# A change to a kernel

A Trainium2 kernel in raw Bass. Each change is traced through the code before it is run; then its result is given, and at the end why.

## The inputs

From the reference program:

~~~python
D_MODEL = 1024
BATCH = 1
SEQ = 1024
DEPTH = 2
HEAD_DIM = 64
N_MIXERS = 4
HEADS_PER_MIXER = D_MODEL // (N_MIXERS * HEAD_DIM)
GROUP_WIDTH = HEADS_PER_MIXER * HEAD_DIM
MIX_WIDTH = N_MIXERS * GROUP_WIDTH
BLOCK = 128
NORM_EPS = 1e-6
MLA_Q_RANK = 192
MLA_KV_RANK = 128
MLA_NOPE = 32
MLA_ROPE = 32
MLA_V = HEAD_DIM
ROPE_BASE = 10000.0
DILATED_PAIRS = ((128, 1), (512, 4), (2048, 16))
DIL_ALIGN = BLOCK * 16
SWA_WINDOW = 128
SWA_KV_HEADS = 2
SWA_GROUP = HEADS_PER_MIXER // SWA_KV_HEADS
N_GROUPS = 4
EXPERTS_PER_GROUP = 8
N_EXPERTS = N_GROUPS * EXPERTS_PER_GROUP
TOP_K = 2
D_EXPERT = 256
EXPERT_BLOCK = 128
IN_SPLITS = (MLA_Q_RANK, MLA_KV_RANK, MLA_ROPE, 3 * GROUP_WIDTH, 3 * GROUP_WIDTH, HEADS_PER_MIXER, GROUP_WIDTH, 2 * SWA_KV_HEADS * HEAD_DIM)
IN_WIDTH = sum(IN_SPLITS)
kernel_name = 'hybrid_headgroup_mla_dilated_fox_swa_hmoe'
_drawn_inputs = setup_inputs
def setup_inputs(seed: int = 0) -> dict:
    key = jax.random.key(seed)
    ks = jax.random.split(key, 20)
    def nrm(k, shape, scale):
        return jax.random.normal(k, shape, jnp.float32) * scale
    def gain(k, shape):
        return 1.0 + 0.02 * jax.random.normal(k, shape, jnp.float32)
    H = HEADS_PER_MIXER
    return {
        'x': nrm(ks[0], (BATCH, SEQ, D_MODEL), 1.0),
        'norm1_g': gain(ks[1], (DEPTH, D_MODEL)),
        'w_in': nrm(ks[2], (DEPTH, D_MODEL, IN_WIDTH), D_MODEL ** -0.5),
        'mla_gcq': gain(ks[3], (DEPTH, MLA_Q_RANK)),
        'mla_gckv': gain(ks[4], (DEPTH, MLA_KV_RANK)),
        'mla_wuq': nrm(ks[5], (DEPTH, MLA_Q_RANK, H * (MLA_NOPE + MLA_ROPE)), MLA_Q_RANK ** -0.5),
        'mla_wukv': nrm(ks[6], (DEPTH, MLA_KV_RANK, H * (MLA_NOPE + MLA_V)), MLA_KV_RANK ** -0.5),
        'qk_gq': gain(ks[7], (DEPTH, N_MIXERS, HEAD_DIM)),
        'qk_gk': gain(ks[8], (DEPTH, N_MIXERS, HEAD_DIM)),
        'fox_bf': 2.0 + 0.5 * jax.random.normal(ks[9], (DEPTH, H), jnp.float32),
        'sink': nrm(ks[10], (DEPTH, H), 0.5),
        'w_o': nrm(ks[11], (DEPTH, MIX_WIDTH, D_MODEL), 0.5 * MIX_WIDTH ** -0.5),
        'norm2_g': gain(ks[12], (DEPTH, D_MODEL)),
        'w_rg': nrm(ks[13], (DEPTH, D_MODEL, N_GROUPS), D_MODEL ** -0.5),
        'b_rg': nrm(ks[14], (DEPTH, N_GROUPS), 0.01),
        'w_re': nrm(ks[15], (DEPTH, D_MODEL, N_EXPERTS), D_MODEL ** -0.5),
        'b_re': nrm(ks[16], (DEPTH, N_EXPERTS), 0.01),
        'w1': nrm(ks[17], (DEPTH, N_EXPERTS, D_MODEL, D_EXPERT), D_MODEL ** -0.5),
        'w3': nrm(ks[18], (DEPTH, N_EXPERTS, D_MODEL, D_EXPERT), D_MODEL ** -0.5),
        'w2': nrm(ks[19], (DEPTH, N_EXPERTS, D_EXPERT, D_MODEL), D_EXPERT ** -0.5),
    }
def setup_inputs(seed=0):
    import zlib
    import numpy as np
    out = dict(_drawn_inputs(seed))
    spreads = {}
    factors = {'norm1_g': 2.763,
     'mla_gcq': 6.918,
     'mla_gckv': 5.742,
     'qk_gq': 3.596,
     'qk_gk': 4.575,
     'sink': 8.0}
    for name, (base, spread) in spreads.items():
        noise = np.random.default_rng([zlib.crc32(name.encode()), seed]).standard_normal(out[name].shape)
        drawn = base * np.exp(spread * noise) if base else spread * noise
        out[name] = jnp.asarray(drawn.astype(out[name].dtype))
    for name, factor in factors.items():
        out[name] = (out[name] * factor).astype(out[name].dtype)
    return out
~~~

## The kernel

This version passes the check below. Parts that the changes do not touch are left out, as marked.

~~~python
import itertools
from contextlib import ExitStack
import concourse.bass as bass
from concourse import mybir
ALU = mybir.AluOpType
ACT = mybir.ActivationFunctionType
AX = mybir.AxisListType
F32 = mybir.dt.float32
I32 = mybir.dt.int32
U32 = mybir.dt.uint32
P = 128
EPS = 1e-6
NEG = -1e30
HD = 64
HEADS = 4
MIXERS = 4
# ... lines 17 to 24 left out
        self.sem, self.per_pass = sem, per_pass
    def at(self, done, k):
        return done * self.per_pass + k
def trunk(nc, ins, consts, scratch, out):
    x_in = ins["x"]
    _, SEQ, D = x_in.shape
    L = ins["w_in"].shape[0]
    NT = SEQ // P
    KT = D // P
    E = ins["w1"].shape[1]
# ... lines 35 to 37 left out
    R = NG + E
# ... lines 39 to 46 left out
    with ctx:
        def sb(name, shape, dt=F32):
            return ctx.enter_context(nc.sbuf_tensor(name, shape, dt))
        def counted(name, per_pass):
            return Signal(ctx.enter_context(nc.semaphore(name)), per_pass)
        r_proj = sb("r_proj", [P, NT * sum(widths)])
        r_win = sb("r_win", [P, KT * W1D])
        r_tile = sb("r_tile", [P, 8 * SEQ])
        bank_pairs = [ctx.enter_context(nc.psum_tensor(f"banks{b}", [P, 1024], F32)) for b in range(4)]
        banks = [bank_pairs[b // 2][:, 512 * (b % 2):512 * (b % 2) + 512] for b in range(8)]
        fixed = sb("fixed", [P, 5 * P + 2 * NT * (NROPE // 2) + 1 + 2 * NT + 2])
        ident, ones, upto, before = (fixed[:, n * P:(n + 1) * P] for n in range(4))
        iota = fixed[:, 4 * P:5 * P]
        after = itertools.accumulate((5 * P, NT * NROPE, 1, 2 * NT, 1, 1))
        cos_sin, pick, targets, key_col, expert_col = (fixed[:, a:b] for a, b in itertools.pairwise(after))
# ... lines 62 to 81 left out
        cum = sb("cum", [P, NT, HEADS])
# ... lines 83 to 89 left out
        s.NT = NT
        s.NG = NG
        s.R = R
# ... lines 93 to 95 left out
        s.r_win = r_win
# ... lines 97 to 107 left out
            def _(sp):
                def load_x(j):
                    sp.dma_start(r_tile[:, j * D:(j + 1) * D], x_f[j * P:(j + 1) * P]).then_inc(
                        project_sems.x[j].sem, 16)
                sp.dma_start(fixed[:, :], consts["fixed"]).then_inc(start_loads.sem, 16)
                load_x(0)
            @block.vector
            def _(dve):
                nc.vector.memset(eps[:, :], EPS)
                nc.vector.memset(gain_raw[:, :], 1.0)
                nc.vector.memset(gain_qk[:, :], 1.0)
                nc.vector.memset(gain_lat[:, :], 1.0)
                nc.vector.memset(junk[:, :], 0.0).then_inc(start_sets.sem, 1)
        s.project_sems = project_sems
        s.D = D
        s.E = E
        s.F = F
        s.PER = PER
        s.SEQ = SEQ
        s.bank_pairs = bank_pairs
# ... lines 128 to 132 left out
        s.before = before
        s.consts = consts
        s.cos_sin = cos_sin
        s.cum = cum
# ... lines 137 to 141 left out
        s.ident = ident
        s.iota = iota
# ... lines 144 to 146 left out
        s.pick = pick
# ... lines 148 to 150 left out
        s.r_proj = r_proj
# ... lines 152 to 175 left out
        for layer in range(L):
# ... lines 177 to 182 left out
            def _(sp):
                for w_in in project_sems.w_in:
                    sp.wait_ge(w_in.sem, 16 * L)
                sp.wait_ge(project_sems.small.sem, project_sems.small.at(L, 0))
class Shared:
    pass
def bcast(ap, shape):
    return ap.to_broadcast(shape)
# ... lines 191 to 218 left out
def load_w_in(sp, s, g, layer, chunks=range(len(CHUNKS))):
# ... lines 220 to 223 left out
    sig = s.counted
    NT = s.NT
# ... lines 226 to 238 left out
    g.mm = sig("projected", 6 * NT)
# ... lines 240 to 257 left out
    half = s.NT // 2
# ... lines 259 to 270 left out
def project(nc, s, g, layer, block):
    P_, NT, KT = P, s.NT, s.KT
    D = s.D
# ... lines 274 to 286 left out
    bk = s.banks
# ... lines 288 to 293 left out
    def blockfn(block):
        @block.sync
        def _(sp):
            if layer == 0:
                load_w_in(sp, s, g, 0, (0,))
                sp.dma_start(x_t[1], s.x_f[P:2 * P]).then_inc(g.x[1].sem, 16)
                load_w_in(sp, s, g, 0, range(1, len(CHUNKS)))
            sp.dma_start(w_l[:, 0:GW], ins["mla_wuq"][layer][0:128]).then_inc(g.wl.sem, 16)
            sp.dma_start(w_l[0:64, GW:2 * GW], ins["mla_wuq"][layer][128:192]).then_inc(g.wl.sem, 16)
            sp.dma_start(w_l[:, 2 * GW:2 * GW + 384], ins["mla_wukv"][layer]).then_inc(g.wl.sem, 16)
            for dst, src in late_tables(s, layer):
                sp.dma_start(dst, src).then_inc(g.late.sem, 16)
            for t in range(NT):
                j = t % 2
                if layer > 0:
                    sp.wait_ge(g.xa.sem, g.xa.at(layer - 1, 4 * (t + 1)))
                    sp.dma_start(s.out_f[t * P:(t + 1) * P], x_t[j]).then_inc(g.xs[j].sem, 16)
                if t + 2 < NT:
                    sp.wait_ge(g.uT.sem, g.uT.at(layer, 2 * (t + 1)))
                    if layer > 0:
                        load_y(sp, s, g, t + 2)
                        sp.wait_ge(g.xs[j].sem, g.xs[j].at(layer - 1, 16 * (t // 2 + 1)))
                    sp.dma_start(x_t[j], (s.x_f if layer == 0 else s.h_dram)[(t + 2) * P:(t + 3) * P]).then_inc(
                        g.x[j].sem, 16)
# ... lines 318 to 325 left out
            def tile(i, j, last):
                t = 2 * i + j
                def chunk(c):
                    n = 6 * j + c
                    b = n % 3
                    if layer == 0 or c < 2:
                        pe.wait_ge(g.w_in[c].sem, g.w_in[c].at(layer, 16))
                    if c == 0:
                        pe.wait_ge(g.uT.sem, g.uT.at(layer, 2 * t + 2))
                    prev = n - 3
                    reads = 7 * (prev // 6) + (prev % 6 + 1) + (1 if prev % 6 >= 4 else 0)
                    if n > 0:
                        pe.wait_ge(g.mo.sem, g.mo.at(layer, 14 * i + reads + 3))
                    for k in range(KT):
                        mm = pe.matmul(bk[b][:, 0:CHUNKS[c]], uT[j][:, k, :], w_ch[c][:, k, :],
                                       start=(k == 0), stop=(k == KT - 1))
                    mm.then_inc(g.mm.sem, 1)
                chunk(0)
                chunk(1)
                if not last:
                    transpose_x(i + (j + 1) // 2, (j + 1) % 2)
                chunk(2)
                chunk(3)
                pe.wait_ge(g.mo.sem, g.mo.at(layer, 7 * t + 4))
                for n, (a, b) in enumerate(((0, 128), (128, 192), (192, 320))):
                    mm = pe.transpose(bk[5][0:b - a, n * P:(n + 1) * P], lat[j][:, a:b], s.ident[:, :])
                mm.then_inc(g.lT.sem, 1)
                chunk(4)
                chunk(5)
                pe.wait_ge(g.lo.sem, g.lo.at(layer, 3 * t + 3))
                pe.wait_ge(g.wl.sem, layer * 48 + 48)
                pe.wait_ge(g.ao.sem, g.ao.at(layer, 4 * t + 1))
                pe.matmul(bk[6][:, 0:GW], latT[j][:, 0, :], w_l[:, 0:GW], start=True, stop=False)
                pe.matmul(bk[6][:, 0:GW], latT[j][0:64, 1, :], w_l[0:64, GW:2 * GW], start=False, stop=True)
                pe.matmul(bk[7][:, 0:384], latT[j][:, 2, :], w_l[:, 2 * GW:2 * GW + 384],
                          start=True, stop=True).then_inc(g.am.sem, 1)
# ... lines 362 to 369 left out
        def _(act):
# ... lines 371 to 384 left out
            def tile(i, j, last):
# ... lines 386 to 408 left out
                nc.scalar.activation(latT_flat[j][:, 192:320], lat[j][:, 192:320], ACT.Square, scale=128 ** -0.5,
                                     accum_out=s.rl[:, j, 0, 1:2]).then_inc(g.l_sq.sem, 1)
                act.wait_ge(g.l_sq.sem, g.l_sq.at(layer, 2 * t + 2))
                nc.scalar.activation(s.rl[:, j, 1, :], s.rl[:, j, 0, :], ACT.Sqrt,
                                     bias=s.eps[:, 0:1]).then_inc(g.l_rt.sem, 1)
# ... lines 414 to 424 left out
                for n in range(3):
                    q = 64 if n == 1 else P
                    nc.scalar.activation(latT[j][0:q, n, :], bk[5][0:q, n * P:(n + 1) * P], ACT.Copy,
                                         scale=s.gain_lat[0:q, n:n + 1]).then_inc(g.lo.sem, 1)
# ... lines 429 to 445 left out
        def _(dve):
# ... lines 447 to 473 left out
            def tile(i, j, last):
                t = 2 * i + j
                if not last:
                    evac_x(i + (j + 1) // 2, (j + 1) % 2)
                if layer > 0 and not (isinstance(i, int) and i == NT // 2 - 1):
                    add_rows(i + 1, j)
                if t > 0:
                    head_scales(g.hrt.at(layer, t), s.rs[:, t - 1, :])
                if last:
                    sum_squares(g.sq.at(layer, 4 * t + 1), s.ssq[:, t, 8:16], sqb[:, 512:1024])
                dve.wait_ge(g.l_rt.sem, g.l_rt.at(layer, t + 1))
                nc.vector.reciprocal(s.rl[:, j, 2, :], s.rl[:, j, 1, :]).then_inc(g.l_r.sem, 1)
                pa = pm[0][:, t, :]
                kva = bk[7][:, 0:384].rearrange("p (h c) -> p h c", h=HEADS)
                ka = pa[:, GW:2 * GW].rearrange("p (h c) -> p h c", h=HEADS)
                if last:
                    head_scales(g.hrt.at(layer, NT), s.rs[:, t, 8:16])
                dve.wait_ge(g.am.sem, g.am.at(layer, t + 1))
                dve.wait_ge(g.l_r.sem, g.l_r.at(layer, t + 1))
                nc.vector.tensor_scalar(pa[:, 0:GW], bk[6][:, 0:GW], s.rl[:, j, 2, 0:1], None,
                                        ALU.mult).then_inc(g.ao.sem, 1)
                nc.vector.tensor_scalar(ka[:, :, 0:NNOPE], kva[:, :, 0:NNOPE], s.rl[:, j, 2, 1:2], None,
                                        ALU.mult).then_inc(g.ao.sem, 1)
                nc.vector.tensor_scalar(pa[:, 2 * GW:3 * GW].rearrange("p (h c) -> p h c", h=HEADS),
                                        kva[:, :, NNOPE:NNOPE + HD], s.rl[:, j, 2, 1:2], None,
                                        ALU.mult).then_inc(g.ao.sem, 1)
                nc.vector.tensor_tensor(ka[:, :, NNOPE:HD],
                                        bcast(lat[j][:, 320:352].unsqueeze(1), [P, HEADS, NROPE]),
                                        bcast(s.ones[:, 0:NROPE].unsqueeze(1), [P, HEADS, NROPE]),
                                        ALU.mult).then_inc(g.ao.sem, 1)
                if not last:
                    sum_squares(g.sq.at(layer, 4 * t + 4), s.ssq[:, t, :], sqb)
# ... lines 506 to 527 left out
        def _(pool):
# ... lines 529 to 534 left out
            def scale(t, m):
# ... lines 536 to 578 left out
MIXER_OF = (1, 0, 2, 3)
# ... lines 580 to 584 left out
        self.qb, self.j = qb, j
        self.kb0 = max(0, qb - 1) if m == 3 else 0
        self.nb = qb + 1 - self.kb0
        self.nk = self.nb * P
        self.bank, self.at = bank, at
class Step:
    def __init__(self, i, pair, k, blocks, last):
        self.i, self.pair, self.k, self.last = i, pair, k, last
# ... lines 593 to 595 left out
        self.items, at = [], 0
        for n, qb in enumerate(blocks):
# ... lines 598 to 602 left out
        self.slot = i % 3
        self.groups = [(g, min(4, at - g)) for g in range(0, at, 4)]
def plan_steps(nt):
    steps = []
    for pair in range(PAIRS):
# ... lines 608 to 614 left out
def plan_ring(steps):
    ring = [("qk", (0, q), "va"[q % 2]) for q in range(4)]
    for st in steps:
# ... lines 618 to 623 left out
    ring.append(("norm", (PAIRS - 1, 1), "a"))
    return ring
def norm_at(st):
    out = []
    if st.k == 0 and st.pair > 0:
        out.append((st.pair - 1, 1))
    if st.k == 2:
# ... lines 631 to 637 stand in the diff
    if st.window:
        return [(st.pair + 1, 2 * st.k + n) for n in range(2)] if st.k < 2 else []
    return [(st.pair + 1, st.k)] if st.k < 4 else []
def attend_signals(s):
    sig = s.counted
    NT = s.NT
    steps = plan_steps(NT)
    ring = plan_ring(steps)
    n = len(steps)
# ... lines 647 to 652 stand in the diff
    g.wo = sig("w_o_loaded", 16)
    g.lg = sig("logits_done", n)
    g.mx = sig("logits_biased", sum(len(st.items) for st in steps))
    g.nf = sig("sink_floors", sum(len(st.items) for st in steps if st.window) // 2)
    g.ex = sig("weights_ready", sum(len(st.items) for st in steps))
    g.tp = sig("ring_filled", len(ring))
    g.ra = sig("ring_emptied_scalar", sum(who == "a" for _, _, who in ring))
    g.rv = sig("ring_emptied_vector", sum(who == "v" for _, _, who in ring))
    g.pv = sig("values_summed", n)
# ... lines 662 to 664 left out
    g.on = sig("heads_normalised", 2 * PAIRS)
    return g
def attend(nc, s, g, layer, block):
    NT, SEQ = s.NT, s.SEQ
    HALF = NT // 2
    bk, pm = s.banks, s.pm
    w = s.r_win
    steps = plan_steps(NT)
    ring = plan_ring(steps)
    ring_at = {(kind, key): n for n, (kind, key, _) in enumerate(ring)}
    def cut(at, n, count):
        return [w[:, at + j * n:at + (j + 1) * n] for j in range(count)]
    qT, kT = cut(2048, 1024, 2), cut(4096, 1024, 2)
    weights = cut(6144, 2048, 3)
    pT = cut(12288, 2048, 2)
    bias = cut(16384, 1024, 2)
    r_s = w[:, 18432:18944]
    small = w[:, 18944:19104].rearrange("p (a x j b) -> p a x j b", a=5, x=2, j=2)
    negmax, floor, den, sinkexp, rden = (small[:, n] for n in range(5))
    causal = s.w_lat[:, 0:SEQ]
    mixT = s.r_tile[:, :].rearrange("p (t k n) -> p k t n", t=NT, k=8)
# ... lines 686 to 691 stand in the diff
        if st.window:
            return bias[st.pair % 2][:, 2 * P * (x.j + 1) - x.nk:2 * P * (x.j + 1)]
        if st.m == 1:
            return dilated[st.pair % 2][x.j][:, SEQ - x.nk:SEQ]
        return causal[:, SEQ - x.nk:SEQ]
    def last_of(pair):
        return sum(st.pair <= pair for st in steps)
    def items_to(i):
        return sum(len(st.items) for st in steps[:i + 1])
    def step_of(pair, qb):
        return next(st for st in steps if st.pair == pair and qb in st.qbs)
    def emptied(n, who):
        return sum(w_ == who for _, _, w_ in ring[:n + 1])
    def wait_bank_empty(eng, n):
        who = ring[n][2]
        sem = g.ra if who == "a" else g.rv
        eng.wait_ge(sem.sem, sem.at(layer, emptied(n, who)))
    def ring_bank(kind, key):
        return bk[4 + ring_at[kind, key] % RING]
# ... lines 711 to 714 left out
    def _(sp):
        sp.wait_ge(gp.mm.sem, gp.mm.at(layer, 6 * NT - 5))
        for h in range(2):
            sp.dma_start(dilated[0][h], s.consts["dilated"][h]).then_inc(g.dil[0].sem, 16)
        sp.wait_ge(gp.mm.sem, gp.mm.at(layer, 6 * NT))
        for h in range(2):
            sp.dma_start(dilated[1][h], s.consts["dilated"][2 + h]).then_inc(g.dil[1].sem, 16)
        sp.wait_ge(gp.am.sem, gp.am.at(layer, NT))
# ... lines 723 to 730 stand in the diff
    @block.tensor
    def _(pe):
        def take(kind, key):
            n = ring_at[kind, key]
            if n >= RING:
                wait_bank_empty(pe, n - RING)
            return bk[4 + n % RING]
        def transpose_heads(pair, q):
# ... lines 739 to 741 left out
            bank = take("qk", (pair, q))
# ... lines 743 to 751 left out
            mm.then_inc(g.tp.sem, 1)
        def sum_fox():
            bank = take("fox", 0)
            pe.wait_ge(g.fxd.sem, g.fxd.at(layer, 3))
            ls = s.fox[:, 1]
            pe.matmul(bank[:, 0:NT * HEADS], s.upto[:, :], ls.rearrange("p t h -> p (t h)"),
                      start=True, stop=False)
            for t in range(NT - 1):
                left = NT - 1 - t
                mm = pe.matmul(bank[:, (t + 1) * HEADS:NT * HEADS], s.ones[:, :],
# ... lines 762 to 776 stand in the diff
            pe.wait_ge(g.rd.sem, g.rd.at(layer, 2 * pair + half + 1))
            for b in range(HALF):
                for j in range(2):
                    qb = HALF * half + b
                    mm = pe.matmul(bank[HD * j:HD * (j + 1), b * P:(b + 1) * P],
                                   bcast(rden[:, pair % 2, j, qb:qb + 1], [P, HD]), s.ident[:, :],
                                   start=True, stop=True)
            mm.then_inc(g.tp.sem, 1)
        def logits(st):
            x = st.pair % 2
            if st.k == 0:
# ... lines 788 to 795 stand in the diff
                two = st.items[2 * n:2 * n + 2]
                at, nk = two[0].kb0 * P, two[0].nk
                for c in range(0, nk, 512):
                    cw = min(512, nk - c)
                    for it in two:
# ... lines 801 to 813 stand in the diff
            ready = sum(it.at < at + count for it in st.items)
            pe.wait_ge(g.ex.sem, g.ex.at(layer, items_to(st.i - 1) + ready))
            bank = take("w", (st.i, n))
            for b in range(count):
                mm = pe.transpose(bank[:, b * P:(b + 1) * P],
                                  weights[st.slot][:, (at + b) * P:(at + b + 1) * P], s.ident[:, :])
            mm.then_inc(g.tp.sem, 1)
        def values(st):
            pe.wait_ge(g.ra.sem, g.ra.at(layer, groups_done(st.i, "a")))
            if len(st.groups) > 1:
                pe.wait_ge(g.rv.sem, g.rv.at(layer, groups_done(st.i, "v")))
            if st.qbs[0] % HALF == 0 and st.i > 0:
                pe.wait_ge(g.on.sem, g.on.at(layer, 2 * st.pair + st.qbs[0] // HALF))
            for n, qb in enumerate(st.qbs):
                two = st.items[2 * n:2 * n + 2]
# ... lines 829 to 836 left out
            mm.then_inc(g.pv.sem, 1)
# ... lines 838 to 845 left out
        for st in steps:
            if st.i + AHEAD < len(steps):
                logits(steps[st.i + AHEAD])
            for n in range(len(st.groups)):
                transpose_weights(st, n)
            if st.i > 0:
# ... lines 852 to 865 stand in the diff
        for q in (1, 3):
            a, half = q // 2, q % 2
            act.wait_ge(g.tp.sem, g.tp.at(layer, q + 1))
            nc.scalar.activation((qT, kT)[a][0][:, 512 * half:512 * half + 512], ring_bank("qk", (0, q)), ACT.Copy,
                                 scale=s.gain_qk[:, MIXERS * a + MIXER_OF[0]:MIXERS * a + MIXER_OF[0] + 1]).then_inc(
                                     g.ra.sem, 1)
        def forget_gates():
# ... lines 873 to 875 left out
            nc.scalar.activation(s.fox[:, 1], s.fox[:, 1], ACT.Exp, scale=-1.0).then_inc(g.fxa.sem, 1)
            act.wait_ge(g.fxa.sem, g.fxa.at(layer, 2))
            nc.scalar.activation(s.fox[:, 2], s.fox[:, 1], ACT.Ln, bias=s.ones[:, 0:1]).then_inc(g.fxa.sem, 1)
        def exponentials(st):
            x = st.pair % 2
            for n, it in enumerate(st.items):
                if st.window:
                    act.wait_ge(g.nf.sem, g.nf.at(layer, (items_to(st.i - 1) - items_to(last_of(5) - 1) + n) // 2 + 1))
                else:
                    act.wait_ge(g.mx.sem, g.mx.at(layer, items_to(st.i - 1) + n + 1))
                p = weights[st.slot][:, it.at * P:(it.at + it.nb) * P]
                top = (floor if st.window else negmax)[:, x, it.j, it.qb:it.qb + 1]
                nc.scalar.activation(p, p, ACT.Exp, bias=top, scale=-1.0,
                                     accum_out=den[:, x, it.j, it.qb:it.qb + 1]).then_inc(g.ex.sem, 1)
        def weights_out(st, n):
            at, count = st.groups[n]
            act.wait_ge(g.tp.sem, g.tp.at(layer, ring_at["w", (st.i, n)] + 1))
# ... lines 893 to 901 left out
        def sink_terms(x, half):
            b = slice(HALF * half, HALF * (half + 1))
            for j in range(2):
                h = 2 * x + j
                ins = nc.scalar.activation(sinkexp[:, x, j, b], floor[:, x, j, b], ACT.Exp,
                                           bias=s.sink_b[:, h:h + 1])
# ... lines 908 to 910 left out
        for st in steps:
# ... lines 912 to 923 left out
    @block.vector
    def _(dve):
        def heads_out(pair, q):
            a, half, m = q // 2, q % 2, MIXER_OF[pair // 2]
            dve.wait_ge(g.tp.sem, g.tp.at(layer, ring_at["qk", (pair, q)] + 1))
            nc.vector.tensor_scalar((qT, kT)[a][pair % 2][:, 512 * half:512 * half + 512],
# ... lines 930 to 943 stand in the diff
                dve.wait_ge(g.win[x].sem, g.win[x].at(layer, 32))
            dve.wait_ge(g.lg.sem, g.lg.at(layer, st.i + 1))
# ... lines 946 to 951 stand in the diff
                    out=weights[st.slot][:, it.at * P:(it.at + it.nb) * P],
                    in0=s.bank_pairs[it.j][:, at:at + it.nk], in1=tab(st, it), scale=1.0, scalar=3e38,
                    op0=ALU.add, op1=ALU.min,
                    accum_out=negmax[:, x, it.j, it.qb:it.qb + 1]).then_inc(g.mx.sem, 1)
                if st.window and it.j == 1:
                    dve.wait_ge(g.mx.sem, g.mx.at(layer, items_to(st.i - 1) + n + 1))
                    nc.vector.scalar_tensor_tensor(
                        out=floor[:, x, :, it.qb], in0=s.sink_b[:, 2 * x:2 * x + 2], scalar=-1.0,
                        in1=negmax[:, x, :, it.qb], op0=ALU.mult, op1=ALU.min).then_inc(g.nf.sem, 1)
        def weights_out(st, n):
            at, count = st.groups[n]
            dve.wait_ge(g.tp.sem, g.tp.at(layer, ring_at["w", (st.i, n)] + 1))
            if st.i >= 2:
                dve.wait_ge(g.pv.sem, g.pv.at(layer, st.i - 1))
            nc.vector.tensor_copy(pT[st.i % 2][:, at * P:(at + count) * P],
                                  ring_bank("w", (st.i, n))[:, 0:count * P]).then_inc(g.rv.sem, 1)
        def invert(pair, half):
            m, x = MIXER_OF[pair // 2], pair % 2
            b = slice(HALF * half, HALF * (half + 1))
            dve.wait_ge(g.ex.sem, g.ex.at(layer, items_to(step_of(pair, HALF * (half + 1) - 1).i)))
            if m == 3:
                dve.wait_ge(g.sk.sem, g.sk.at(layer, 2 * x + half + 1))
                nc.vector.tensor_tensor(den[:, x, :, b], den[:, x, :, b], sinkexp[:, x, :, b],
                                        ALU.add).then_inc(g.sa.sem, 1)
                dve.wait_ge(g.sa.sem, g.sa.at(layer, 2 * x + half + 1))
            nc.vector.reciprocal(rden[:, x, :, b], den[:, x, :, b]).then_inc(g.rd.sem, 1)
        def normalise(pair, half):
            dve.wait_ge(g.pv.sem, g.pv.at(layer, step_of(pair, HALF * (half + 1) - 1).i + 1))
# ... lines 980 to 988 left out
        def last_heads(step):
            if step == 0:
                dve.wait_ge(gp.mo.sem, gp.mo.at(layer, 7 * NT + 3))
                nc.vector.tensor_tensor(s.fox[:, 0], s.fg[:, :, :],
                                        bcast(s.fox_b[:, :].unsqueeze(1), [P, NT, HEADS]),
                                        ALU.add).then_inc(g.fxd.sem, 1)
# ... lines 995 to 997 left out
            elif step == 2:
# ... lines 999 to 1001 left out
                nc.vector.tensor_tensor(s.fox[:, 1], s.fox[:, 1], s.fox[:, 2], ALU.subtract).then_inc(g.fxd.sem, 1)
            elif step == FOX_AT:
                dve.wait_ge(g.tp.sem, g.tp.at(layer, ring_at["fox", 0] + 1))
                nc.vector.tensor_copy(cum, ring_bank("fox", 0)[:, 0:NT * HEADS].rearrange(
                    "p (t h) -> p t h", h=HEADS)).then_inc(g.rv.sem, 1)
# ... lines 1007 to 1009 left out
        for i in range(AHEAD):
            bias_and_max(steps[i])
        for st in steps:
            if st.i + AHEAD < len(steps):
                bias_and_max(steps[st.i + AHEAD])
            for pair, half in norm_at(st):
# ... lines 1016 to 1023 stand in the diff
                normalise(pair, half)
            last_heads(st.i)
# ... lines 1026 to 1030 left out
    with eng.Fori(peeled, n - 1) as i:
        body(i)
    body(n - 1)
# ... lines 1034 to 1040 stand in the diff
        self.pair = col % 3 == 2
# ... lines 1042 to 1056 stand in the diff
    NT, E = s.NT, s.E
    g = Shared()
    g.wr = sig("router_weights_loaded", 32)
# ... lines 1060 to 1078 left out
    g.kr = sig("key_steps", 1)
    g.rk = sig("rank_steps", RANK_STEPS)
    g.rd = sig("ranked_counts_out", 1)
    g.id = sig("expert_numbers_ready", 1)
# ... lines 1083 to 1087 left out
    units = plan_units(E)
# ... lines 1089 to 1095 left out
    g.gx = [sig(f"tokens_gathered{j}", 16 * even[j]) for j in range(2)]
# ... lines 1097 to 1099 left out
    g.to = sig("tokensT_ready", 2 * U)
# ... lines 1101 to 1105 left out
    g.ym = sig("expert_rows_done", U)
# ... lines 1107 to 1115 left out
    g.st = sig("output_stored", 16 * NT)
    return g
def weight_sets(s):
# ... lines 1119 to 1125 stand in the diff
    bk, pairs, ins = s.banks, s.bank_pairs, s.ins
    w = s.r_proj
    units = plan_units(E)
    U = len(units)
# ... lines 1130 to 1135 left out
    at = [12288]
    def take(n, dt=F32):
        at[0] += n
        assert at[0] <= 14848
        return w[:, at[0] - n:at[0]].bitcast(dt)
    w_r = take(KT * R).rearrange("p (k n) -> p k n", k=KT)
    gl, gm, em = (take(8 * NT).rearrange("p (t n) -> p t n", t=NT) for _ in range(3))
    lg, gi, ei = [take(E) for _ in range(2)], [take(8, U32) for _ in range(2)], [take(8, U32) for _ in range(2)]
# ... lines 1144 to 1155 left out
    key_row, keys, above, limits = (take(E) for _ in range(4))
    key, count_of, rank, limit = (take(1) for _ in range(4))
# ... lines 1158 to 1171 left out
    def rows(dram, t):
# ... lines 1173 to 1182 left out
    def load_x(eng, t):
# ... lines 1184 to 1187 left out
        eng.dma_start(x_t[t % 2], rows(src, t)).then_inc(g.x[t % 2].sem, 16)
    with nc.Block() as block:
        @block.sync
        def _(sp):
# ... lines 1192 to 1196 left out
                g.wr.sem, 16)
            if not last_layer:
                load_w_in(sp, s, s.project_sems, layer + 1, range(2))
# ... lines 1200 to 1207 stand in the diff
                        sp.dma_start(w13[c][:, n], ins[name][layer, e].rearrange("(p k) n -> p k n", k=KT)).then_inc(
                            g.w13[c].sem, 16)
                def load_w2(c, e):
                    sp.dma_start(w2[c], ins["w2"][layer, e].rearrange("(k p) n -> p k n", p=P)).then_inc(
                        g.w2[c].sem, 16)
                def following(n):
                    out = []
                    for c in units[n].sets:
                        u = next((u for u in units[n + 1:] if c in u.sets), None)
# ... lines 1217 to 1232 stand in the diff
                    if taken:
                        sp.wait_ge(g.hm.sem, g.hm.at(done, n + 1))
                    for c, e in taken:
                        load_w13(c, e)
                    if left:
                        sp.wait_ge(g.ym.sem, g.ym.at(done, n))
                    for c, e in left:
# ... lines 1240 to 1246 stand in the diff
                        wait_alone(sp, s, w_in.sem, w_in.at(done, 32))
                for j in range(2):
# ... lines 1249 to 1253 left out
            else:
                for t in range(NT):
                    for k in range(2):
                        sp.dma_start(yg[t][k], rows(s.y_dram, k * NT + t)).then_inc(g.yg[t].sem, 16)
                for t in range(NT):
                    sp.wait_ge(g.ad.sem, 2 * (t + 1))
                    sp.dma_start(rows(s.out_f, t), h_t[t]).then_inc(g.st.sem, 16)
                sp.wait_ge(g.st.sem, 16 * NT)
        @block.gpsimd
        def _(pool):
            pool.wait_ge(g.h.sem, g.h.at(layer, NT))
            for j in range(2):
                nc.gpsimd.memset(xg[j], 0.0).then_inc(g.xz.sem, 1)
            wait_alone(pool, s, g.hs.sem, g.hs.at(layer, 16 * NT))
            wait_alone(pool, s, g.xz.sem, 2 * (layer + 1))
            def gather(n):
                col = units[n].col
                nc.gpsimd.indirect_dma_start(
                    out=xg[n % 2], out_offset=None, in_=s.h_dram,
                    in_offset=bass.IndirectOffsetOnAxis(ap=slot_rows[:, col:col + 1], axis=0),
                    bounds_check=NT * P - 1, oob_is_err=False).then_inc(g.gx[n % 2].sem, 16)
            def scatter(n):
                col = E + units[n].col
                nc.gpsimd.indirect_dma_start(
                    out=s.y_dram, out_offset=bass.IndirectOffsetOnAxis(ap=slot_rows[:, col:col + 1], axis=0),
                    in_=y_t[n % 2], in_offset=None,
                    bounds_check=2 * NT * P - 1, oob_is_err=False).then_inc(g.ys[n % 2].sem, 16)
            with passes(pool):
                done = count(pool)
                wait_alone(pool, s, g.ix.sem, g.ix.at(done, 1) + layer)
                for n in range(U + 4):
                    if 2 <= n < U:
                        wait_alone(pool, s, g.xt.sem, g.xt.at(done, n - 1))
                    if n < U:
                        gather(n)
                    if n >= 4:
                        wait_alone(pool, s, g.ya.sem, g.ya.at(done, n - 3))
                        wait_alone(pool, s, g.yv.sem, g.yv.at(done, n - 3))
                        scatter(n - 4)
                next_round(pool)
        @block.tensor
        def _(pe):
# ... lines 1296 to 1459 left out
        def _(act):
# ... lines 1461 to 1463 left out
            def scale(t):
# ... lines 1465 to 1468 left out
                nc.scalar.activation(squares, h_t[t], ACT.Square, scale=D ** -0.5,
                                     accum_out=s.rx[:, t % 2, 0:1]).then_inc(g.sq.sem, 1)
                act.wait_ge(g.sq.sem, g.sq.at(layer, t + 1))
                nc.scalar.activation(s.rx[:, t % 2, 1:2], s.rx[:, t % 2, 0:1], ACT.Sqrt,
                                     bias=s.eps[:, 0:1]).then_inc(g.rt.sem, 1)
# ... lines 1474 to 1481 left out
            with passes(act):
                done = count(act)
                def first_half(n):
                    j, col = n % 2, units[n].col
# ... lines 1486 to 1488 left out
                    nc.scalar.activation(y_t[j][:, 0:512], bk[6][:, :], ACT.Copy,
                                         scale=slot_gates[:, col:col + 1]).then_inc(g.ya.sem, 1)
                act.wait_ge(g.sg.sem, g.sg.at(done, 1) + layer)
                for n in range(U):
                    j, col = n % 2, E + units[n].col
                    act.wait_ge(g.hm.sem, g.hm.at(done, n + 1))
                    nc.scalar.activation(sil[j], bk[2 + j][:, 0:F], ACT.Silu,
                                         scale=slot_gates[:, col:col + 1]).then_inc(g.sl.sem, 1)
# ... lines 1497 to 1504 left out
        def _(dve):
# ... lines 1506 to 1617 left out
            def rows_out(n):
                v.tensor_scalar(row_less, bk[0][:, 0:27], NT * P - SKIP, -float(NT * P), ALU.is_ge,
                                ALU.mult).then_inc(g.row.sem, 1)
                v.tensor_scalar(slot_rows[:, E:E + 27], bk[0][:, 0:27], SKIP, None, ALU.add)
                wait_alone(dve, s, g.row.sem, n)
                v.scalar_tensor_tensor(out=slot_rows[:, 0:27], in0=row_less, scalar=SKIP, in1=bk[0][:, 0:27],
                                       op0=ALU.add, op1=ALU.add).then_inc(g.ix.sem, 1)
            def gates_out():
                for c in range(2):
                    ins = v.tensor_copy(slot_gates[:, E * c:E * c + 27], bk[6][:, E * c:E * c + 27])
                ins.then_inc(g.sg.sem, 1)
            dve.wait_ge(s.project_sems.late.sem, s.project_sems.late.at(layer, 48))
# ... lines 1630 to 1638 stand in the diff
                h_tile(t)
                evac_hT(t)
                choose(t)
# ... lines 1642 to 1650 left out
            v.tensor_copy(ids[0:1, :], bk[4][0:1, 0:E]).then_inc(g.id.sem, 1)
            v.tensor_copy(limits, bk[4][:, 2 * E:3 * E])
            v.tensor_reduce(cnt[0:1, 0:1], bk[4][0:1, E:E + FULL], AX.X, ALU.max).then_inc(g.nr.sem, 1)
            dve.wait_ge(g.nr.sem, g.nr.at(layer, 1))
            v.scalar_tensor_tensor(out=cnt[0:1, 1:2], in0=bk[4][0:1, E + FULL:E + FULL + 1], scalar=2.0,
                                   in1=cnt[0:1, 0:1], op0=ALU.mult, op1=ALU.max).then_inc(g.nr.sem, 1)
            dve.wait_ge(g.nr.sem, g.nr.at(layer, 2))
            v.tensor_scalar(cnti[0:1, :], cnt[0:1, 1:2], float(P - 1), None, ALU.add).then_inc(g.nr.sem, 1)
# ... lines 1659 to 1663 left out
            v.tensor_tensor(slots_t[2 * E:P, :], bk[3][2 * E:P, 0:P], slots_t[2 * E:P, :], ALU.add).then_inc(
# ... lines 1665 to 1668 left out
            with passes(dve):
# ... lines 1670 to 1678 left out
                def second_half(n):
                    j, col = n % 2, units[n].col
# ... lines 1681 to 1708 left out
                for n in range(U):
                    j, col = n % 2, E + units[n].col
# ... lines 1711 to 1731 left out
            if last_layer:
                for t in range(NT):
                    dve.wait_ge(g.yg[t].sem, 32)
                    for k in range(2):
                        v.tensor_tensor(h_t[t], h_t[t], yg[t][k], ALU.add).then_inc(g.ad.sem, 1)
# ... lines 1737 to 1744 left out
def tables(seq, experts_n):
# ... lines 1746 to 1753 left out
    mult = sum(((dist >= 0) & (dist <= w) & (dist % dl == 0)).astype(np.float64)
               for w, dl in ((128, 1), (512, 4), (2048, 16)))
    dilated = [np.where(mult > 0, np.log(np.maximum(mult, 1)) - sl * dist, NEG) for sl in slopes[HEADS:]]
    near = p[:, None] + P - np.arange(2 * P)[None, :]
    window = [np.where((near >= 0) & (near < P), -sl * near, NEG) for sl in slopes[:HEADS]]
    f = np.float32
# ... lines 1760 to 1767 stand in the diff
    return {
        "fixed": np.concatenate([a.astype(f) for a in fixed], 1),
        "causal": np.where(dist >= 0, 0.0, BIG).astype(f),
        "dilated": -np.stack(dilated).astype(f), "window": -np.stack(window).astype(f),
# ... lines 1772 to 1795 left out
~~~

## The check

Each version is built for the chip and then run in the instruction-level simulator with its race detector on. The run must end, and the outputs must be finite and agree with the reference within bounds. A version can fail by a data race, a semaphore race, a deadlock, NaN or inf, wrong values, a read of memory that it has not written, or a refusal by the build. The simulator fills memory that was never written with NaN and refuses most reads of bytes that still belong to an earlier tile.

## Change 1, to the kernel above

~~~diff
--- before.py
+++ after.py
@@ -631,7 +631,7 @@
         out.append((st.pair, 0))
     return out
 def cum_at(st):
-    return [(st.pair + 1, st.k)] if (st.pair + 1) // 2 == 2 and st.k < 2 else []
+    return [(st.pair + 1, st.k // 2, st.k % 2)] if (st.pair + 1) // 2 == 2 and st.k < 4 else []
 def heads_at(st):
     if st.pair + 1 == PAIRS:
         return []
@@ -647,6 +647,8 @@
     g = Shared()
     g.fxd = sig("fox_vector_steps", 3)
     g.fxa = sig("fox_scalar_steps", 3)
+    g.cd = sig("forget_tables_ready", HEADS)
+    g.lw = sig("earlier_keys_biased", sum(it.qb > 0 for st in steps if st.m == 2 for it in st.items))
     g.causal = sig("causal_table_loaded", 16)
     g.dil = [sig(f"dilated_tables_loaded{j}", 32) for j in range(2)]
     g.win = [sig(f"window_tables_loaded{j}", 32) for j in range(2)]
@@ -686,6 +688,8 @@
     s.w_o = s.r_proj[:, 0:8192].rearrange("p (k n) -> p k n", k=8)
     cum = s.cum[:, :, :]
     dilated = [cut(0, 1024, 2), bias]
+    cum_keys = [cut(0, 1024, 2), [s.r_proj[:, 8192 + 1024 * j:9216 + 1024 * j] for j in range(2)]]
+    cum_diag = [bias, [s.r_proj[:, 10240 + 1024 * j:11264 + 1024 * j] for j in range(2)]]
     gp = s.project_sems
     O = bk[7]
     def tab(st, x):
@@ -723,8 +727,8 @@
         sp.dma_start(causal, s.consts["causal"]).then_inc(g.causal.sem, 16)
         sp.wait_ge(g.pv.sem, g.pv.at(layer, last_of(3)))
         sp.dma_start(s.w_o, s.ins["w_o"][layer].rearrange("(k p) n -> p k n", p=P)).then_inc(g.wo.sem, 16)
+        sp.wait_ge(g.mx.sem, g.mx.at(layer, items_to(last_of(4) - 1)))
         for x in range(2):
-            sp.wait_ge(g.lg.sem, g.lg.at(layer, last_of(4 + x)))
             for j in range(2):
                 sp.dma_start(bias[x][:, 2 * P * j:2 * P * (j + 1)], s.consts["window"][2 * x + j]).then_inc(
                     g.win[x].sem, 16)
@@ -762,15 +766,13 @@
                                bcast(ls[:, t:t + 1, :], [P, left, HEADS]),
                                start=False, stop=(t == NT - 2))
             mm.then_inc(g.tp.sem, 1)
-        def spread_cum(pair, half):
-            bank = take("cum", (pair, half))
+        def spread_cum(pair, j, half):
+            bank = take("cum", (pair, j, half))
             pe.wait_ge(g.rv.sem, g.rv.at(layer, emptied(ring_at["fox", 0], "v")))
+            h = 2 * (pair % 2) + j
             for t in range(4):
-                for j in range(2):
-                    h = 2 * (pair % 2) + j
-                    mm = pe.matmul(bank[HD * j:HD * (j + 1), t * P:(t + 1) * P],
-                                   bcast(cum[:, 4 * half + t, h:h + 1], [P, HD]), s.ident[:, :],
-                                   start=True, stop=True)
+                mm = pe.matmul(bank[:, t * P:(t + 1) * P], bcast(cum[:, 4 * half + t, h:h + 1], [P, P]),
+                               s.ident[:, :], start=True, stop=True)
             mm.then_inc(g.tp.sem, 1)
         def spread_norm(pair, half):
             bank = take("norm", (pair, half))
@@ -788,8 +790,6 @@
                 pe.wait_ge(g.rv.sem, g.rv.at(layer, emptied(ring_at["qk", (st.pair, 3)], "v")))
                 if st.i == 0:
                     pe.wait_ge(g.ra.sem, g.ra.at(layer, 2))
-                if st.m == 2:
-                    pe.wait_ge(g.rv.sem, g.rv.at(layer, emptied(ring_at["cum", (st.pair, 1)], "v")))
             if st.i > 0:
                 pe.wait_ge(g.mx.sem, g.mx.at(layer, items_to(st.i - 1)))
             for n, qb in enumerate(st.qbs):
@@ -801,13 +801,7 @@
                         rows = slice(HD * it.j, HD * (it.j + 1))
                         mm = pe.matmul(bk[2 * it.j + it.bank + c // 512][:, 0:cw],
                                        qT[x][rows, qb * P:(qb + 1) * P], kT[x][rows, at + c:at + c + cw],
-                                       start=True, stop=st.m != 2)
-                    if st.m == 2:
-                        for it in two:
-                            rows = slice(HD * it.j, HD * (it.j + 1))
-                            mm = pe.matmul(bk[2 * it.j + it.bank + c // 512][:, 0:cw],
-                                           bcast(s.pick[rows, :], [HD, P]), bias[x][rows, at + c:at + c + cw],
-                                           start=False, stop=True)
+                                       start=True, stop=True)
             mm.then_inc(g.lg.sem, 1)
         def transpose_weights(st, n):
             at, count = st.groups[n]
@@ -852,14 +846,24 @@
                 values(steps[st.i - 1])
             for pair, half in norm_at(st):
                 spread_norm(pair, half)
-            for pair, half in cum_at(st):
-                spread_cum(pair, half)
+            for key in cum_at(st):
+                spread_cum(*key)
             for pair, q in heads_at(st):
                 transpose_heads(pair, q)
             if st.i == FOX_AT:
                 sum_fox()
         values(steps[-1])
         spread_norm(PAIRS - 1, 1)
+    @block.gpsimd
+    def _(pool):
+        pool.wait_ge(g.causal.sem, g.causal.at(layer, 16))
+        for pair in range(4, 6):
+            for j in range(2):
+                pool.wait_ge(g.rv.sem, g.rv.at(layer, emptied(ring_at["cum", (pair, j, 1)], "v")))
+                nc.gpsimd.tensor_tensor(cum_diag[pair % 2][j].rearrange("p (t n) -> p t n", n=P),
+                                        cum_keys[pair % 2][j].rearrange("p (t n) -> p t n", n=P),
+                                        bcast(causal[:, SEQ - P:SEQ].unsqueeze(1), [P, NT, P]),
+                                        ALU.add).then_inc(g.cd.sem, 1)
     @block.scalar
     def _(act):
         act.wait_ge(gp.gq.sem, gp.gq.at(layer, 1))
@@ -930,14 +934,37 @@
                                     ring_bank("qk", (pair, q)),
                                     s.gain_qk[:, MIXERS * a + m:MIXERS * a + m + 1], None,
                                     ALU.mult).then_inc(g.rv.sem, 1)
-        def cum_out(pair, half):
-            dve.wait_ge(g.tp.sem, g.tp.at(layer, ring_at["cum", (pair, half)] + 1))
-            nc.vector.tensor_copy(bias[pair % 2][:, 512 * half:512 * half + 512],
-                                  ring_bank("cum", (pair, half))).then_inc(g.rv.sem, 1)
+        def cum_out(pair, j, half):
+            dve.wait_ge(g.tp.sem, g.tp.at(layer, ring_at["cum", (pair, j, half)] + 1))
+            if j + half == 0:
+                dve.wait_ge(g.pv.sem, g.pv.at(layer, last_of(1)))
+            nc.vector.tensor_copy(cum_keys[pair % 2][j][:, 512 * half:512 * half + 512],
+                                  ring_bank("cum", (pair, j, half))).then_inc(g.rv.sem, 1)
+        def forget_and_max(st):
+            x = st.pair % 2
+            lower = [it for it in st.items if it.qb > 0]
+            for it in lower:
+                at, nk = 512 * it.bank, it.nk - P
+                nc.vector.tensor_tensor_reduce(
+                    out=weights[st.slot][:, it.at * P:it.at * P + nk],
+                    in0=s.bank_pairs[it.j][:, at:at + nk], in1=cum_keys[x][it.j][:, 0:nk], scale=1.0, scalar=3e38,
+                    op0=ALU.add, op1=ALU.min, accum_out=floor[:, x, it.j, it.qb:it.qb + 1]).then_inc(g.lw.sem, 1)
+            if lower:
+                done = sum(it.qb > 0 for sp_ in steps[:st.i + 1] if sp_.m == 2 for it in sp_.items)
+                dve.wait_ge(g.lw.sem, g.lw.at(layer, done))
+            for it in st.items:
+                at, nk = 512 * it.bank, it.nk - P
+                nc.vector.tensor_tensor_reduce(
+                    out=weights[st.slot][:, it.at * P + nk:it.at * P + nk + P],
+                    in0=s.bank_pairs[it.j][:, at + nk:at + nk + P], in1=cum_diag[x][it.j][:, nk:nk + P], scale=1.0,
+                    scalar=floor[:, x, it.j, it.qb:it.qb + 1] if it.qb > 0 else 3e38,
+                    op0=ALU.add, op1=ALU.min, accum_out=negmax[:, x, it.j, it.qb:it.qb + 1]).then_inc(g.mx.sem, 1)
         def bias_and_max(st):
             x = st.pair % 2
             if st.k == 0 and st.m == 0:
                 dve.wait_ge(g.causal.sem, g.causal.at(layer, 16))
+            if st.k == 0 and st.m == 2:
+                dve.wait_ge(g.cd.sem, g.cd.at(layer, 2 * x + 2))
             if st.k == 0 and st.m == 1:
                 dve.wait_ge(g.dil[x].sem, g.dil[x].at(layer, 32))
             if st.k == 0 and st.window:
@@ -946,6 +973,9 @@
             if st.i >= 3:
                 last = ring_at["w", (st.i - 3, len(steps[st.i - 3].groups) - 1)]
                 dve.wait_ge(g.tp.sem, g.tp.at(layer, last + 1))
+            if st.m == 2:
+                forget_and_max(st)
+                return
             for n, it in enumerate(st.items):
                 at = 512 * it.bank
                 nc.vector.tensor_tensor_reduce(
@@ -1016,8 +1046,8 @@
                 invert(pair, half)
             for n in range(1, len(st.groups), 2):
                 weights_out(st, n)
-            for pair, half in cum_at(st):
-                cum_out(pair, half)
+            for key in cum_at(st):
+                cum_out(*key)
             for pair, q in heads_at(st):
                 heads_out(pair, q)
             for pair, half in norm_at(st):
@@ -1034,7 +1064,8 @@
 def first(i):
     return isinstance(i, int) and i == 0
 SKIP = 4096.0
-FULL, AT_ONCE = 18, 2
+FULL, AT_ONCE = 18, 4
+FIRST_KEY = 2.0 ** 18
 class Unit:
     def __init__(self, col, sets):
         self.col, self.sets = col, sets
@@ -1042,15 +1073,16 @@
         self.ranks = [FULL + col // 3 * 2, FULL + col // 3 * 2 + 1] if self.pair else [col // 3 * 2 + col % 3]
 def plan_units(experts_n):
     shared = (experts_n - FULL) // 2
-    cols = [3 * (f // 2) + f % 2 for f in range(FULL)] + [3 * i + 2 for i in range(shared)]
-    units, used = [], [0] * 4
-    for col in sorted(cols):
-        odd = 1 if col <= 3 * shared else 3
-        u = Unit(col, [2, 3] if col % 3 == 2 else [0 if col % 3 == 0 else odd])
+    singles = [3 * (f // 2) + f % 2 for f in range(FULL)]
+    units = [Unit(col, [c]) for c, col in enumerate(singles[:AT_ONCE])]
+    for i in range(shared):
+        units.append(Unit(3 * i + 2, [0, 1]))
+        units += [Unit(singles[AT_ONCE + 2 * i + c], [2 + c]) for c in range(2)]
+    used = [0] * 4
+    for u in units:
         u.use = [used[c] for c in u.sets]
         for c in u.sets:
             used[c] += 1
-        units.append(u)
     return units
 def route_signals(s):
     sig = s.counted
@@ -1119,7 +1151,7 @@
     n = s.KT * 2 * s.F + s.F // P * s.D
     at = s.KT * s.coff[-1] + s.KT * CHUNKS[-1] - 2 * n
     assert at >= s.KT * s.coff[2]
-    return [s.r_proj[:, 15104:15104 + n], s.r_win[:, at:at + n], s.r_win[:, at + n:at + 2 * n], s.r_proj[:, 0:n]]
+    return [s.r_win[:, at:at + n], s.r_win[:, at + n:at + 2 * n], s.r_proj[:, 15104:15104 + n], s.r_proj[:, 0:n]]
 CHOICE_STEPS, PLACE_STEPS, GATE_STEPS, RANK_STEPS = 14, 6, 6, 7
 def route_experts(nc, s, g, layer):
     NT, KT, D, R, NG, E, F = s.NT, s.KT, s.D, s.R, s.NG, s.E, s.F
@@ -1200,8 +1232,6 @@
             with passes(sp):
                 done = count(sp)
                 def expert(rank):
-                    if rank < AT_ONCE:
-                        return rank
                     return sp.value_load(ids[0:1, rank:rank + 1], min_val=0, max_val=E - 1)
                 def load_w13(c, e):
                     for n, name in enumerate(("w1", "w3")):
@@ -1217,16 +1247,12 @@
                         if u:
                             out.append((c, u.ranks[u.sets.index(c)]))
                     return out
-                for n, u in enumerate(units[:3]):
-                    if n == AT_ONCE:
-                        sp.wait_ge(g.id.sem, g.id.at(layer, 1))
-                    experts = [expert(r) for r in u.ranks]
-                    if n == AT_ONCE:
+                for c in range(AT_ONCE):
+                    if c == 3:
                         sp.wait_ge(g.h.sem, g.h.at(layer, NT))
-                        sp.wait_ge(g.gx[0].sem, g.gx[0].at(done, 16))
-                    for c, e in zip(u.sets, experts):
-                        load_w13(c, e)
-                        load_w2(c, e)
+                    load_w13(c, c)
+                    load_w2(c, c)
+                sp.wait_ge(g.id.sem, g.id.at(layer, 1))
                 left = []
                 for n in range(U):
                     taken = [(c, expert(r)) for c, r in following(n)]
@@ -1240,7 +1266,6 @@
                         load_w2(c, e)
                     left = taken
                     if n == U - 2 and not last_layer:
-                        sp.wait_ge(g.ym.sem, g.ym.at(done, 3 * (E - FULL) // 2))
                         load_w_in(sp, s, s.project_sems, layer + 1, range(2, len(CHUNKS)))
                 if not last_layer:
                     for w_in in s.project_sems.w_in[2:]:
@@ -1630,9 +1655,11 @@
             v.memset(gl[:, :, NG:8], NEG)
             v.memset(upto_now[1], 0.0)
             v.memset(rank_of, 0.0)
-            v.tensor_scalar(above, s.iota[:, 0:E], float(AT_ONCE), 2.0 ** 20, ALU.is_lt, ALU.mult).then_inc(g.kr.sem, 1)
+            v.tensor_scalar(above, s.iota[:, 0:E], -FIRST_KEY, AT_ONCE * FIRST_KEY, ALU.mult, ALU.add).then_inc(
+                g.kr.sem, 1)
             dve.wait_ge(g.kr.sem, g.kr.at(layer, 1))
-            v.tensor_tensor(key_row, above, s.iota[:, 0:E], ALU.subtract)
+            v.scalar_tensor_tensor(out=key_row, in0=above, scalar=0.0, in1=s.iota[:, 0:E], op0=ALU.max,
+                                   op1=ALU.subtract)
             for j in range(2):
                 v.memset(code[j][:, :, E:2 * E], 0.0)
             for t in range(NT):
@@ -1760,8 +1787,8 @@
     pairs = np.repeat(p[:, None] + P * np.arange(nt)[None, :], 2, 1) - SKIP
     targets = pairs + seq * (np.arange(2 * nt) % 2)[None, :]
     e = np.arange(experts_n)
-    keys = np.where(e < AT_ONCE, 2.0 ** 20, 0) - e
-    copies = np.where(p // experts_n == 1, -2.0 ** 20, np.tile(keys, P // experts_n))
+    keys = np.maximum(AT_ONCE - e, 0) * FIRST_KEY - e
+    copies = np.where(p // experts_n == 1, -FIRST_KEY, np.tile(keys, P // experts_n))
     fixed = [np.eye(P), np.ones((P, P)), p[:, None] <= p[None, :], p[:, None] < p[None, :],
              np.tile(p, (P, 1)), cs.reshape(P, -1), p[:, None] % HD == 0, targets,
              copies[:, None], p[:, None] % experts_n]
~~~

### Trace

**Step 1. Hunks in order.**
- `cum_at`: keys become (pair, j, half) for `st.k < 4`.
- New semaphores `cd` (4 per pass) and `lw`.
- New tables `cum_keys` (r_win 0:2048; r_proj 8192:10240) and `cum_diag` (`bias`; r_proj 10240:12288).
- SP: window loads wait once on `mx` for pair 4 instead of on `lg` per pair.
- PE: `spread_cum` fills all 128 rows for one head. The `cum` wait and the `pick` matmul are gone from `logits`.
- New Pool section adds the diagonal causal block.
- DVE: `cum_out`, `forget_and_max`, a `cd` wait.
- Routing: `AT_ONCE` = 4, `FIRST_KEY`, new `plan_units`, reordered `weight_sets`, new initial loads, and the `ym` wait before `load_w_in` removed. Key tables changed.

**Step 2. Are the forget tables the same function?** Before, PE added `bias` row HD*j, which held cum[key], through `pick`. Now `bcast(cum..., [P, P])` against `s.ident` gives cum[key] on every row, and DVE adds it. For qb = 0, `nk` = 0, only the diagonal op runs, and `scalar` is 3e38. For qb = 7, `nk` = 896: the lower op covers 0:896 and the diagonal op 896:1024. `causal[:, SEQ - P:SEQ]` is the diagonal block that every query block used before. The values agree.

**Step 3. Ordering inside `forget_and_max`.** `floor` is written with `lw`, and DVE waits for the cumulative `lw` count before reading it as a scalar. The Trainium skill's page on VectorE says that a same-engine read after write of a [P,1] scalar needs such a wait; it is here. Each `mx` increment follows that wait, so ACT's in-place exp and PE's next logits, which wait on `mx`, come after the lower reads. The `tp` wait on the weights slot stands above the new branch. Whether the builder accepts an AP as `scalar` of this op is not shown; `floor` is an SBUF fp32 [P,1], a legal pointer scalar form.

**Step 4. Pool and `cd`.** Pool's operands are all SBUF, which it may access. It waits on `causal` and on `rv` through (pair, j, 1). Counts are 2 after pair 4 and 4 after pair 5; DVE waits `2 * x + 2` = 2, then 4. Could DVE wait on Pool before it has emptied the bank Pool needs? Halves (4,·,·) are emptied in steps k = 0..3 of pair 3. The first step of pair 4 is handled AHEAD steps early, and PE's `logits` there already needs `qk` (pair, 3), emptied at k = 3. The same distance covers `cum`, so no cycle appears.

**Step 5. Table storage.** r_win 0:2048 and `bias` held the dilated tables, read in pairs 0 and 1 (`MIXER_OF` starts with 1). `cum_out` first waits `pv` at `last_of(1)`. For r_proj 8192:12288, the `w_o` load of 0:8192 ends below it; the exact placement of `pm` is left out. SP's window load waits for every `mx` of pair 4, the only reader of `bias` as `cum_diag`; pair 5 reads r_proj. That replacement holds.

**Step 6. Routing keys.** Experts 0..3 get 4, 3, 2, 1 times 2^18, minus e; the others get −e. The maximum is 2^20, exact in fp32. The row and column forms agree, and the choice of experts 0..3 as ranks 0..3 matches `load_w13(c, c)`. The hidden count term is not visible.

**Step 7. Units, by hand.** E = 32, FULL = 18, so shared = 7 and U = 25. Units 0..3 are singles on sets 0, 1, 2, 3. Then for i = 0..6, unit 4+3i is a pair on [0, 1], unit 5+3i is on [2], unit 6+3i on [3]. The last ones are unit 21 on [3], unit 22 on [0, 1], unit 23 on [2], unit 24 on [3]. Singles used: 4 + 14 = 18, which fits. Each set has 8 uses.

**Step 8. Initial loads.** Set 3 is r_proj 0:6144, over `w_o`; it waits for `g.h` at NT. Set 2 is r_proj 15104:21248, loaded without a wait, as that region was when it was set 0. Set 1 is the upper part of r_win, which formerly waited for `h` and `gx[0]`. Whether scratch lies there early is in left-out lines. `ids` is read only after the `g.id` wait.

**Step 9. SP in a middle trip.** At n = 4 (pair [0, 1]) `following` gives unit 7 for both sets. SP waits `hm` 5 and loads w13. At n = 5 it waits `ym` 5, meaning units 0..4 are done, and loads w2 for those sets. The rule is therefore that `ym` at n protects unit n−1.

**Step 10. SP's last trips, where the wait was removed.** What orders `load_w_in(..., range(2, ...))` after the last reader of sets 0 and 1?
- n = 21: set 3 is followed by unit 24, so SP waits `hm` 22 and loads w13; `left` = [(3, e)].
- n = 22: `following(22)` is empty, since sets 0 and 1 have no later unit. `left` gives a wait for `ym` 22, so units 0..21 are done. Then `left` = [].
- n = 23: `following(23)` is empty, `left` is empty: no wait. n == U − 2, so the w_in loads start.

Unit 22 needs `ym` 23 before sets 0 and 1 are free. SP has only `ym` 22.

**Step 11. Do the bytes overlap?** n = 8·2·256 + 2·1024 = 6144. Sets 0 and 1 are now `s.r_win[:, at:at + 2 * n]`, ending at the end of the last w_in chunk, and the assert puts `at` at or above `KT * s.coff[2]`. Chunks 2 onward fill exactly from that point to the end, so both sets are overwritten. Unit 22's w2 matmuls complete with the 23rd `ym`, after the count SP waited for. The removed `ym` wait was for `3 * (E - FULL) // 2` = 21 in the old plan, whose last r_win unit was index 20. The new last one is index 22, and nothing stands in its place. Could `load_w_in` wait inside itself? Its body is left out, but it receives `s.project_sems`, not the route's `g`, so it likely has no `ym` wait. A DMA on SP's queue has no order against PE's reads apart from semaphores.

**Step 12. Weighing.** The attention half closes on its waits; its main unknown is the AP scalar in `tensor_tensor_reduce`. The routing half leaves the layer-0 prefetch of w_in for layer 1 unordered with unit 22's reads of sets 0 and 1. The missing order exists on every schedule, so the race detector should report it; corrupted expert weights would be the consequence. The forecast is a data race.

Verdict before the run: it fails with a data race (chance of passing: 6 in 100).

### Result

The version failed with a data race.

~~~text
RaceCondition: Single-core race (core 0)
WRITE(r_win) without proper synchronization with prior op WRITE(r_win) that updates w2_loaded0 to 128, but this WRITE only waited on w2_loaded0 >= 112. Both are SDMA packets (numbered per (queue, engine) ring, over the whole run, in the order their producers registered them): prior is packets on HWDGE queue of SP (qSPDynamicHW) engines 0,1,2,3,4,5,6,7,8,9,10,11,12,13,14,15 (#127 on engine 0); current is packets on HWDGE queue of SP (qSPDynamicHW) engines 0,1,2,3,4,5,6,7,8,9,10,11,12,13,14,15 (#134 on engine 0): same ring (engine 0), but no packet from #127 up to (not including) #134 carries DM [cut]
Prior Instruction I-5139 :  SP DMACopy wait:S[expert_rows_done]>=R[SP_tmp_5103] out=[dt.float32@r_win_set+11040:[[19232, 128], [1024, 2], [1, 1024]], R64[SP_bcreg0_lo:SP_bcreg0_hi]] in=[dt.float32@in_w2_set:R[SP_tmp_5108][[1024, 128], [131072, 2], [1, 1024]], R64[SP_bcreg0_lo:SP_bcreg0_hi]] queue=qSPDynamicHW mode=Copy oob_is_err=True cce_op=AluOpType.bypass single_packet=False ant_dge_precooked=True  update:S[w2_loaded0]+=16
Current Instruction I-5164 :  SP DMACopy out=[dt.float32@r_win_set+8960:[[19232, 128], [384, 8], [1, 384]]] in=[dt.float32@in_w_in_set+2462816:[[2404, 1024], [1, 1], [1, 384]]] queue=qSPDynamicHW mode=Copy oob_is_err=True cce_op=AluOpType.bypass single_packet=False ant_dge_precooked=False  update:S[w_in_loaded3]+=16
~~~

## Trying a fix

Steps 10 and 11 found it: I-5139, unit 22's w2 load into set 0, raises `w2_loaded0` to 128; I-5164, a `load_w_in` write, is ordered only after 112. A repair must order `load_w_in` after the 23rd `ym`. The ring explanation is cut.

~~~diff
--- before.py
+++ after.py
@@ -1267,4 +1267,5 @@
                     left = taken
                     if n == U - 2 and not last_layer:
+                        sp.wait_ge(g.ym.sem, g.ym.at(done, n))
                         load_w_in(sp, s, s.project_sems, layer + 1, range(2, len(CHUNKS)))
                 if not last_layer:
~~~

At n = 23 the wait covers units 0 to 22, the last users of sets 0 and 1; units 23 and 24 read r_proj. Their expert loads were issued by n = 22, so no cycle arises. The 23rd `ym` likely follows PE's wait for the 128 of `w2_loaded0`, which orders both the load and its reads. The remaining risk is a fault hidden until layer 1, such as wrong values; passing is more likely. Chance of passing: 80 in 100.

The patched version passed the check.

The pass confirms that the added wait closes the reported race and that no other fault shows in the check; the patched version was not run on a chip. The patch cures the fault and keeps the new plan. That the 23rd `ym` follows PE's wait on the last w2 load was a guess at left-out lines, marked "likely"; the pass bears it out, since the added wait is the only line that differs.

## Why change 1 failed

The deciding rule is settled: in one ring a write after an earlier write is not ordered, so a completed wait must cover it. Before the change, the wait for `left` in trip n = 23 did that. Old unit 22 on set 3 is followed by old unit 24, so SP waited for `ym` 23, and the old plan's last r_win unit was index 20. The deleted wait for 21 came after that one and asked for less. In the new plan `left` is empty at n = 23, and the deleted wait, if kept at 21, would not have covered unit 22 either.

A chip would be exposed too: the Trainium skill's DMA page says that two DMAs through the same engine are not ordered, and no wait holds SP behind unit 22's w2 matmuls. Actual corruption was not run.

The trace in hindsight. Steps 10 and 11 decided it, and both hold. The eight uses per set counted in step 7 agree with the message. The checker named unit 22's w2 load as the earlier access, where the trace named PE's reads; the same missing wait covers both.

Step 3's doubt about an AP as `scalar` is settled as to the build, since the version reached the simulator and the patched version keeps that line. Step 8's doubt about early scratch under set 1 and step 5's about the placement of `pm` rested on left-out lines; the pass clears them in the simulator only. Step 11 inferred from its arguments that the left-out body of `load_w_in` has no `ym` wait, and the message bears this out.

To carry over. When a change reorders which units use which weight buffers, whether or not it drops a wait, find the last unit on the bytes that a prefetch overwrites and check that a wait before the prefetch covers that unit's loads and reads. Here that took `ym` 23, and SP had waited for 22.
